# A change to a kernel

A Trainium2 kernel in raw Bass. Each change is traced through the code before it is run; then its result is given, and at the end why.

## The inputs

From the reference program:

~~~python
D_MODEL = 1024
BATCH = 1
SEQ = 512
DEPTH = 1
DEC_BATCH = 1
DEC_SEQ = 64
PAST_LEN = 512
CHUNK = 64
HEAD_DIM = 64
SWA_HEADS = 8
SWA_KV_HEADS = 2
SWA_GROUP = SWA_HEADS // SWA_KV_HEADS
WINDOW = 128
WINDOW_CHUNKS = WINDOW // CHUNK
SB_HEADS = 8
SB_BLOCK = 128
N_BUCKETS = 32
MAX_DISTANCE = 128
D_FF = 4 * D_MODEL
EPS = 1e-6
NEG_INF = -1e30
SWA_Q = SWA_HEADS * HEAD_DIM
SWA_KV = SWA_KV_HEADS * HEAD_DIM
SB_W = SB_HEADS * HEAD_DIM
D_IN = SWA_Q + 2 * SWA_KV + 3 * SB_W + 2 * D_MODEL
SPLITS = (SWA_Q, SWA_Q + SWA_KV, SWA_Q + 2 * SWA_KV, SWA_Q + 2 * SWA_KV + SB_W,
          SWA_Q + 2 * SWA_KV + 2 * SB_W, SWA_Q + 2 * SWA_KV + 3 * SB_W)
kernel_name = "streaming_swa_sink_stickbreak_hybrid_step"
_drawn_inputs = setup_inputs
def setup_inputs(seed: int = 0) -> dict:
    key = jax.random.key(seed)
    ks = jax.random.split(key, 20)
    f = jnp.float32
    def nrm(k, shape, scale):
        return jax.random.normal(k, shape, f) * scale
    swa_cache = min(WINDOW, PAST_LEN)
    return {
        "x_prompt": nrm(ks[0], (BATCH, SEQ, D_MODEL), 1.0),
        "x_sample": nrm(ks[1], (DEC_BATCH, DEC_SEQ, D_MODEL), 1.0),
        "cache_swa_k": nrm(ks[2], (DEPTH, DEC_BATCH, swa_cache, SWA_KV_HEADS, HEAD_DIM), 1.0),
        "cache_swa_v": nrm(ks[3], (DEPTH, DEC_BATCH, swa_cache, SWA_KV_HEADS, HEAD_DIM), 1.0),
        "cache_sb_k": nrm(ks[4], (DEPTH, DEC_BATCH, PAST_LEN, SB_HEADS, HEAD_DIM), 1.0),
        "cache_sb_v": nrm(ks[5], (DEPTH, DEC_BATCH, PAST_LEN, SB_HEADS, HEAD_DIM), 1.0),
        "rel_bias_table": nrm(ks[6], (N_BUCKETS, SWA_HEADS), 0.1),
        "g_norm1": 1.0 + nrm(ks[7], (DEPTH, D_MODEL), 0.05),
        "w_in": nrm(ks[8], (DEPTH, D_MODEL, D_IN), D_MODEL ** -0.5),
        "swa_sinks": nrm(ks[9], (DEPTH, SWA_HEADS), 0.5),
        "w_proj_a": nrm(ks[10], (DEPTH, SWA_Q, D_MODEL), SWA_Q ** -0.5),
        "w_proj_b": nrm(ks[11], (DEPTH, SB_W, D_MODEL), SB_W ** -0.5),
        "w_out": nrm(ks[12], (DEPTH, D_MODEL, D_MODEL), D_MODEL ** -0.5),
        "g_norm2": 1.0 + nrm(ks[13], (DEPTH, D_MODEL), 0.05),
        "w_up": nrm(ks[14], (DEPTH, D_MODEL, D_FF), D_MODEL ** -0.5),
        "w_down": nrm(ks[15], (DEPTH, D_FF, D_MODEL), D_FF ** -0.5),
        "g_final": 1.0 + nrm(ks[16], (D_MODEL,), 0.05),
    }
def setup_inputs(seed=0):
    import zlib
    import numpy as np
    out = dict(_drawn_inputs(seed))
    spreads = {}
    factors = {'cache_sb_k': 2.857, 'rel_bias_table': 8.0, 'swa_sinks': 8.0}
    for name, (base, spread) in spreads.items():
        noise = np.random.default_rng([zlib.crc32(name.encode()), seed]).standard_normal(out[name].shape)
        drawn = base * np.exp(spread * noise) if base else spread * noise
        out[name] = __import__('jax').numpy.asarray(drawn.astype(out[name].dtype))
    for name, factor in factors.items():
        out[name] = (out[name] * factor).astype(out[name].dtype)
    return out
~~~

## The kernel

This version passes the check below. Parts that the changes do not touch are left out, as marked.

~~~python
from contextlib import ExitStack
import numpy as np
import concourse.bass as bass
from concourse import mybir
F32 = mybir.dt.float32
F32R = mybir.dt.float32r
BF16 = mybir.dt.bfloat16
I32 = mybir.dt.int32
ALU = mybir.AluOpType
ACT = mybir.ActivationFunctionType
P = 128
D = 1024
KT = D // P
SEQ, NEW = 512, 64
TOK = SEQ + NEW
# ... lines 16 to 27 left out
NB, RELS = 32, 384
# ... lines 29 to 32 left out
def build(nc, x_prompt, x_sample, cache_swa_k, cache_swa_v, cache_sb_k, cache_sb_v, rel_table, g1, w_in, sinks,
          w_pa, w_pb, w_out, g2, w_up, w_down, gf, consts, onehot, y_prompt, y_sample, p_swa_k, p_swa_v,
          p_sb_k, p_sb_v, s_swa_k, s_swa_v, s_sb_k, s_sb_v):
    with ExitStack() as ctx:
        def sem(name):
            return ctx.enter_context(nc.semaphore(name))
# ... lines 39 to 51 left out
        a_hi = keep("a_hi", [P, KT, TOK], F32R)
        top[0] += 32
        a_lo = keep("a_lo", [P, KT, TOK], F32R)
# ... lines 55 to 58 left out
        ident = keep("ident", [P, P])
# ... lines 60 to 63 left out
        smask = keep("smask", [P, 4 * NEW], BF16)
        gcol = keep("gcol", [P, 2 * KT])
        qscale = keep("qscale", [P, QKV])
        nsink = keep("nsink", [P, SWH])
        ones1 = keep("ones1", [P, 1])
        ss = keep("ss", [P, 8])
        rtok = keep("rtok", [P, 8])
        corr = keep("corr", [P, 8])
        negm = keep("negm", [P, 2, 2])
        snk = keep("snk", [P, 2, 2])
        den = keep("den", [P, 2, 2])
        rden = keep("rden", [P, 2, 2])
        wk = -(-top[0] // 64) * 64
        def work(name, shape, off, dt=F32):
            return at(name, shape, dt, wk + off)
        qkvT = work("qkvT", [P, QKV, TOK], 0)
        sp_hi = work("sp_hi", [P, SBW], 32288, F32R)
        sp_lo = work("sp_lo", [P, SBW], 37920, F32R)
        oa_hi = work("oa_hi", [P, 4, TOK], 43584, F32R)
        oa_lo = work("oa_lo", [P, 4, TOK], 52832, F32R)
        gate = work("gate", [P, KT, TOK], 43584)
        m_a = work("m_a", [P, KT, TOK], 62080)
        ob_hi = work("ob_hi", [P, 4, TOK], 80512, F32R)
        ob_lo = work("ob_lo", [P, 4, TOK], 89760, F32R)
        sp = work("sp", [P, SBW], 8192)
        obt = work("obt", [P, SEQ], 98976)
        cV = work("cV", [P, 4, 512], 0)
        k_st = [at("k_st0", [P, SEQ], F32R, xoff + 10240), at("k_st1", [P, SEQ], F32R, xoff + 12288)]
        q_hi = [at("q_hi0", [P, SEQ], F32R, xoff + 14336), work("q_hi1", [P, SEQ], 0, F32R)]
        q_lo = [at("q_lo0", [P, SEQ], F32R, xoff + 16384), work("q_lo1", [P, SEQ], 2048, F32R)]
        v_st = work("v_st", [P, TT, 2, 2, HD], 4096, F32R)
        vR = at("vR", [P, TT + 1, 512], F32, xoff)
        cKT = at("cKT", [P, 4, PAST], F32, xoff + 10240)
        qa_st = at("qa_st", [P, 2, 4, TOK], F32R, xoff)
        kR = work("kR", [P, TT + 1, 512], 80512)
        ckR = work("ckR", [P, 4, 512], 90784)
        bias = work("bias", [P, SWH, 2 * P], 62080)
        s_sw = work("s_sw", [P, 2, 2, 2 * P], 70272)
        pT_hi = work("pT_hi", [P, 2, 4, P], 74368, F32R)
        pT_lo = work("pT_lo", [P, 2, 4, P], 34592, F32R)
        ka_hi = work("ka_hi", [P, KVH, KEYS], 80512, F32R)
        ka_lo = work("ka_lo", [P, KVH, KEYS], 86144, F32R)
        va_st = work("va_st", [P, 6, KVH, 2, HD], 91808, F32R)
        vaR = work("vaR", [P, 3, P], 97952)
        kaR = work("kaR", [P, 2, P], 99488)
        ckaR = work("ckaR", [P, P], 100512)
        frow = work("frow", [SWH, RELS], 95136)
        oneh = work("oneh", [NB, RELS], 97184)
        table = work("table", [NB, SWH], 99232)
        x_rows = work("x_rows", [P, TT + 1, D], 62080)
        junk = work("junk", [P, D], 82560)
# ... lines 115 to 121 stand in the diff
        F_hi = at("F_hi", [P, 7, 4, HALF], F32R, aoff)
        F_lo = work("F_lo", [P, 7, 4, HALF], 36896, F32R)
        up_t = work("up_t", [P, 2, TOK], 69248)
        up_f = work("up_f", [P, 2, TOK], 73856)
        T_f = work("T_f", [P, 4, HALF], 78464)
        S_f = work("S_f", [P, 4, 4, P], 83072)
        sq = work("sq", [P, 2, TOK], 83072)
        gf_b = work("gf_b", [P, D], 91296)
        rrep2 = work("rrep2", [P, TT + 1, P], 95392)
        sq_sum = work("sq_sum", [P, TOK], 97952)
        x_out = work("x_out", [P, TT + 1, D], 0)
        sq2 = work("sq2", [P, 2, TOK], 20512)
        pan = ctx.enter_context(nc.psum_tensor("pan", [P, 2, 2, 512], F32))
        att = ctx.enter_context(nc.psum_tensor("att", [P, 4, 512], F32))
        x_spill = nc.dram_tensor("x_spill", [P, KT, TOK], F32, kind="Internal").ap()
        rel_rows = nc.dram_tensor("rel_rows", [SWH, RELS], F32, kind="Internal").ap()
        toep = nc.dram_tensor("toep", [P, SWH, RELS], F32, kind="Internal").ap()
        raw_in = [sem("raw_in0"), sem("raw_in1")]
        w_hi_ready, w_lo_ready = sem("w_hi_ready"), sem("w_lo_ready")
        tile_out = sem("tile_out")
        tile_taken = sem("tile_taken")
        x_in, xs_in = [sem("x_in%d" % q) for q in range(4)], sem("xs_in")
        w_first = [sem("w_first0"), sem("w_first1")]
        xa_ready = sem("xa_ready")
# ... lines 146 to 151 stand in the diff
        ss_ready, ss_out, mean_ready, root_ready, rtok_ready = sem("ss_ready"), sem("ss_out"), sem("mean_ready"), sem("root_ready"), sem("rtok_ready")
        rrep_ready, rms_out, rms_ready = sem("rrep_ready"), sem("rms_out"), sem("rms_ready")
        spilled = sem("spilled")
        frow_out, frow_ready, rows_out, toep_out, bias_in = sem("frow_out"), sem("frow_ready"), sem("rows_out"), sem("toep_out"), sem("bias_in")
        ca_in = sem("ca_in")
        va_out, va_hi = sem("va_out"), sem("va_hi")
        sw_staged, sc_out, max_ready = sem("sw_staged"), sem("sc_out"), sem("max_ready")
        exp_ready, den_ready, rden_ready = sem("exp_ready"), sem("den_ready"), sem("rden_ready")
        qa_ready, bias_ready = sem("qa_ready"), sem("bias_ready")
        qa_hi_ready, ka_hi_ready, pT_split = sem("qa_hi_ready"), sem("ka_hi_ready"), sem("pT_split")
        p_ready, pT_out, pT_ready, swo_out, swo_hi, swo_taken = sem("p_ready"), sem("pT_out"), sem("pT_ready"), sem("swo_out"), sem("swo_hi"), sem("swo_taken")
        krows_out, vrows_out, vrows_ready, krows_ready = sem("krows_out"), sem("vrows_out"), sem("vrows_ready"), sem("krows_ready")
        csb_in, ckT_out, ckT_ready = sem("csb_in"), sem("ckT_out"), sem("ckT_ready")
        z_out, nabs_ready, e_ready, l_ready = sem("z_out"), sem("nabs_ready"), sem("e_ready"), sem("l_ready")
        sp_ready, sp_hi_ready, sp_split, tail_out, a_ready = sem("sp_ready"), sem("sp_hi_ready"), sem("sp_split"), sem("tail_out"), sem("a_ready")
        sbo_out, sbo_hi, sbo_taken = sem("sbo_out"), sem("sbo_hi"), sem("sbo_taken")
        kq_hi_ready, kq_ready, v_hi_ready, v_ready = sem("kq_hi_ready"), sem("kq_ready"), sem("v_hi_ready"), sem("v_ready")
        sp_added = sem("sp_added")
        a_hi_ready, a_split, ob_low, obt_ready = sem("a_hi_ready"), sem("a_split"), sem("ob_low"), sem("obt_ready")
        gate_ready, ma_gated = sem("gate_ready"), sem("ma_gated")
        mf_ready, m_hi_ready, m_ready = sem("mf_ready"), sem("m_hi_ready"), sem("m_ready")
        x_back = sem("x_back")
        sq_ready, sq_added, h2_hi_ready, h2_ready = sem("sq_ready"), sem("sq_added"), sem("h2_hi_ready"), sem("h2_ready")
        uf_ready, u_hi_ready = sem("uf_ready"), sem("u_hi_ready")
        t_part, t_ready, t_hi_ready, forms_ready = sem("t_part"), sem("t_ready"), sem("t_hi_ready"), sem("forms_ready")
        sum_ready, d_hi, pair_lo, s_lo = sem("sum_ready"), sem("d_hi"), sem("pair_lo"), sem("s_lo")
        quarter_lo = sem("quarter_lo")
        prod_out, taken = sem("prod_out"), sem("taken")
        xo_out, xo_ready, gf_in, y_ready_v, y_ready_a = sem("xo_out"), sem("xo_ready"), sem("gf_in"), sem("y_ready_v"), sem("y_ready_a")
        zero_ready, newton = sem("zero_ready"), sem("newton")
        stored = sem("stored")
        def sw_cols(t):
            return slice(0, WIN + NEW) if t == TT else slice(P, 2 * P) if t == 0 else slice(0, 2 * P)
        def sw_first(t):
            return 2 * P - WIN - NEW if t == TT else 0
        def sample_pT(kb, kn):
            return att[0:kn, 2, kb * 256:kb * 256 + 256].rearrange("p (e n) -> p e n", e=2)[:, :, 0:NEW]
        def proj_tile(n):
            return 4 * (n // 4) + 2 * (n % 2) + (n // 2) % 2
        def halves(ap):
            return ap.rearrange("p (h t) -> p h t", h=2)
        def pan_out(buf):
            return pan[:, buf, :, 0:HALF]
        def att_wide(pair):
            return att[:, 2 * pair:2 * pair + 2, :].rearrange("p b n -> p (b n)")[:, 0:TOK]
        ACT_X = (1, 3)
        DVE_X = tuple(k for k in range(KT) if k not in ACT_X)
        def x_bank(k):
            return att[:, k % 3, :]
        def landed(slot, count):
            return count - 32 if slot == 0 else count
# ... lines 203 to 215 left out
        V_BANKS = (att[:, 3], pan[:, 1, 0], pan[:, 1, 1], att[:, 3], att[:, 3])
# ... lines 217 to 236 left out
        def _(sp_):
# ... lines 238 to 248 left out
            def x_piece(q):
                cols = slice(q * 2 * P, (q + 1) * 2 * P)
                sp_.dma_start(x_rows[:, 0:TT, cols], x_prompt.rearrange("(t p) d -> p t d", p=P)[:, :, cols]).then_inc(x_in[q], 16)
# ... lines 252 to 271 left out
            sp_.wait_ge(frow_ready, 1)
# ... lines 273 to 275 left out
            sp_.dma_start(toep, rel_rows.unsqueeze(0).to_broadcast([P, SWH, RELS])).then_inc(toep_out, 16)
# ... lines 277 to 279 left out
            sp_.dma_start(bias[:], bass.AP(toep.tensor, P - 1, [[SWH * RELS - 1, P], [RELS, SWH], [1, 2 * P]])).then_inc(bias_in, 16)
# ... lines 281 to 375 left out
                own, other = slice(q * HD, (q + 1) * HD), slice((1 - q) * HD, (2 - q) * HD)
                nc.gpsimd.tensor_tensor(q_lo[q][own], qkvT[own, i + QB, 0:SEQ], q_hi[q][own].bitcast(F32), ALU.subtract)
                nc.gpsimd.tensor_tensor(k_st[q][other], qkvT[own, i + KB, 0:SEQ], k_st[q][own].bitcast(F32), ALU.subtract)
                nc.gpsimd.tensor_tensor(q_lo[q][other], qkvT[own, i + QB, 0:SEQ], q_hi[q][own].bitcast(F32), ALU.subtract).then_inc(kq_ready, 1)
                pool.wait_ge(kq_ready, i * 2 + (q + 1))
            with pool.Fori(0, 5) as b:
                split_body(b, range(4))
            split_body(5, (0, 1, 2))
            stage_low(0, 0, w_lo_ready, first_panel(5) + 3)
            split_body(5, (3,))
            stage_low(0, 1, w_lo_ready, first_panel(5) + 4)
            def unit_splits(b, stage=True):
                for q in range(2):
                    if q:
                        pool.wait_ge(a_split, b * 6 - 30)
                    split_body(b, (2 * q, 2 * q + 1))
                    if stage:
                        stage_low(b - 5, q, w_lo_ready, first_panel(b) + 2 * q + 2)
            unit_splits(6)
            with pool.Fori(7, 9) as b:
                unit_splits(b)
            unit_splits(9, stage=False)
            with pool.Fori(10, 12) as b:
                for j in range(4):
                    split(slot4(j), 1 - j // 2, j % 2, first_panel(b) + j + 1)
            def up_splits(c):
                for n in range(8):
                    split(slot4(n % 4), 1 - n // 2 % 2, n % 2, up_panel(c, n) + 1)
            def quarter_splits(c, p):
                rs = 1 - p % 2
                pool.wait_ge(d_hi, c * 20 + (5 * p + 1))
                for half in (slice(0, 4), slice(4, KT)):
                    nc.gpsimd.tensor_tensor(w_lo[:, 2, half, :], raw[:, rs, half, 0:P], w_hi[:, 2, half, :].bitcast(F32), ALU.subtract).then_inc(pair_lo, 1)
                pool.wait_ge(d_hi, c * 20 + (5 * p + 3))
                nc.gpsimd.tensor_tensor(w_lo[:, 0, 0:4, :], raw[:, rs, 4:8, P:2 * P], w_hi[:, 0, 0:4, :].bitcast(F32), ALU.subtract).then_inc(pair_lo, 1)
            with pool.Fori(0, 3) as c:
                up_splits(c)
                quarter_splits(c, 0)
            up_splits(3)
            for p in range(4):
                quarter_splits(3, p)
        @block.scalar
        def _(act):
            def round_w(panel, j, loads):
                act.wait_ge(raw_in[1 - j // 2], landed(1 - j // 2, loads * 32))
                act.wait_ge(tile_out, 2 * panel - 6)
                nc.scalar.activation(w_hi[:, slot4(j), :, :], raw[:, 1 - j // 2, :, (j % 2) * P:(j % 2 + 1) * P],
                                     ACT.Copy).then_inc(w_hi_ready, 1)
            def round_at(n):
                act.wait_ge(raw_in[n // 2 % 2], landed(n // 2 % 2, (n // 4 + 1) * 32))
                act.wait_ge(tile_out, 2 * n - 6)
# ... lines 427 to 435 stand in the diff
            def squares(n, t):
                w = width(t)
                if n == 0:
                    act.wait_ge(xs_in, 16)
                elif n == 1:
                    for q in range(4):
                        act.wait_ge(x_in[q], 16)
                if n:
                    act.wait_ge(ss_ready, n)
                nc.scalar.activation(junk[0:w, :], x_rows[0:w, t, :], ACT.Square, accum_out=ss[0:w, t:t + 1]).then_inc(ss_ready, 1)
            def round_first(h):
                act.wait_ge(w_first[h], 16)
                nc.scalar.activation(w_hi[:, 0:2, 4 * h:4 * h + 4, :], raw[:, 0, 4 * h:4 * h + 4, :].rearrange("p k (j n) -> p j k n", j=2),
                                     ACT.Copy).then_inc(w_hi_ready, 1)
            for k in range(KT):
                act.wait_ge(xT_out, k + 1)
                nc.scalar.activation(a_hi[:, k, 0:SEQ], x_bank(k), ACT.Copy, scale=gcol[:, k:k + 1]).then_inc(h_hi_ready, 1)
                if k in ACT_X:
                    nc.scalar.activation(xT[:, k, 0:SEQ], x_bank(k), ACT.Copy).then_inc(xa_ready, 1)
                if k == 0:
                    act.wait_ge(xs_scaled, 1)
                    nc.scalar.activation(a_hi[:, :, SEQ:TOK], xs_g[:], ACT.Copy).then_inc(xs_hi, 1)
                    round_first(0)
                elif k == 4:
                    nc.scalar.activation(xT[:, :, SEQ:TOK], att[:, 3, :].rearrange("p (k n) -> p k n", k=KT), ACT.Copy).then_inc(xs_ready, 1)
                elif k == 2:
                    round_first(1)
            squares(0, TT)
            act.wait_ge(frow_out, 1)
            nc.scalar.activation(frow[:], att[0:SWH, 3, 0:RELS], ACT.Copy).then_inc(frow_ready, 1)
            act.wait_ge(raw_in[1], 32)
            nc.scalar.activation(w_hi[:, 2, :, :], raw[:, 1, :, 0:P], ACT.Copy).then_inc(w_hi_ready, 1)
            for t in range(TT):
                squares(t + 1, t)
            act.wait_ge(mean_ready, 1)
            nc.scalar.activation(rtok[:, 0:TT + 1], ss[:, 0:TT + 1], ACT.Sqrt).then_inc(root_ready, 1)
            nc.scalar.activation(w_hi[:, 3, :, :], raw[:, 1, :, P:2 * P], ACT.Copy).then_inc(w_hi_ready, 1)
            act.preload_act_table_set("natural_log_exp_and_others")
            def qa_high(f):
                act.wait_ge(tile_taken, 2 * (2 + f) + 2)
                for e in range(2):
                    own = slice(e * HD, (e + 1) * HD)
                    last = nc.scalar.activation(qa_st[own, e, f, :], qkvT[own, QA + f, :], ACT.Copy)
                last.then_inc(qa_hi_ready, 1)
            round_at(4)
            act.wait_ge(tile_taken, 2)
            for e in range(KVH):
                own = slice(e * HD, (e + 1) * HD)
                for half in (slice(0, HD), slice(HD, P)):
                    nc.scalar.activation(ka_hi[half, e, 0:SEQ], qkvT[own, KA, 0:SEQ], ACT.Copy)
                    last = nc.scalar.activation(ka_hi[half, e, SEQ + WIN:], qkvT[own, KA, SEQ:TOK], ACT.Copy)
# ... lines 487 to 625 left out
            for n in range(KT):
                act.wait_ge(mf_ready, n + 1)
                nc.scalar.activation(a_hi[:, proj_tile(n), :], mg[:, n % 2, 1, :], ACT.Copy).then_inc(m_hi_ready, 1)
                if n % 2:
                    round_next(9, n // 2)
            for n in range(KT):
                act.wait_ge(tile_taken, 2 * (first_panel(10) + n) + 2)
                nc.scalar.activation(h_hi[:, n, :], xT[:, n, :], ACT.Copy, scale=gcol[:, KT + n:KT + n + 1]).then_inc(h2_hi_ready, 1)
# ... lines 634 to 642 left out
            def pair_high(c, p, step):
# ... lines 644 to 647 left out
                elif step == 1:
                    act.wait_ge(sum_ready, c * 16 + (4 * p + 2))
                    nc.scalar.activation(w_hi[:, 3, :, :], S_f[:, 0:2, :, :].rearrange("p s j n -> p (s j) n"), ACT.Copy).then_inc(d_hi, 1)
                elif step == 2:
# ... lines 652 to 674 left out
                for step, done in enumerate((2, 4, 6, 7)):
                    act.wait_ge(prod_out, c * 28 + (7 * p + done))
                    if p < 3:
                        pair_high(c, p + 1, step)
                    else:
                        round_up(c + 1, step)
            act.preload_act_table(ACT.Sqrt)
            for n in range(8):
                up_tile(0, n, norm=n == 0)
            with act.Fori(0, 3) as c:
                for p in range(4):
                    down_pair(c, p)
                for n in range(8):
                    up_tile(c + 1, n)
            act.preload_act_table(ACT.Sqrt)
            def square(b, tile, cols, taken_by, added):
                act.wait_ge(taken, TAKEN0 + taken_by)
                if added:
                    act.wait_ge(sq_added, added)
                nc.scalar.activation(sq2[:, b, cols], xT[:, tile, cols], ACT.Square).then_inc(sq_ready, 1)
            for p in range(3):
                if p:
                    for b in range(2):
                        square(b, 2 * p - 2 + b, slice(0, TOK), 7 * (12 + p) - 1 + b, 11 + 2 * p - 4 + b + 1 if p > 1 else None)
                down_pair(3, p)
            for b in range(2):
                square(b, 4 + b, slice(0, TOK), 7 * 15 - 1 + b, 14 + b)
            square(0, 6, EARLY, 7 * 15 + 4, 16)
            square(1, 7, EARLY, 7 * 15 + 5, 17)
            square(1, 7, LATE, 7 * 15 + 6, None)
            root(3, slice(0, 2))
            def scale(t, cols):
                return nc.scalar.activation(x_out[:, t, cols], x_out[:, t, cols], ACT.Copy, scale=rtok[:, t:t + 1])
            act.wait_ge(rtok_ready, 3)
            act.wait_ge(xo_ready, 10)
            scale(0, slice(0, D // 2))
            square(0, 6, LATE, 7 * 15 + 7, None)
            scale(0, slice(D // 2, D)).then_inc(y_ready_a, 1)
            root(4, slice(2, TT + 1))
            act.wait_ge(rtok_ready, 4)
            act.wait_ge(xo_ready, 12)
            scale(3, slice(0, D)).then_inc(y_ready_a, 1)
            act.wait_ge(y_ready_a, 2)
            act.dma_start(y_prompt[3 * P:4 * P, :], x_out[:, 3, :]).then_inc(stored, 16)
        @block.vector
        def _(dve):
            nc.vector.memset(mask2[:], 0.0).then_inc(warm_ready, 1)
            nc.vector.memset(ss[:], 1.0).then_inc(zero_ready, 1)
            nc.vector.memset(ones1[:], 1.0).then_inc(taken, TAKEN0)
            for first, last_, value in ((0, 4, SCALE), (4, 6, 1.0), (6, 10, SCALE), (10, QKV, 1.0)):
                nc.vector.memset(qscale[:, first:last_], value)
# ... lines 726 to 731 stand in the diff
                nc.vector.memset(mask2[:, 0:P], NEG)
                nc.vector.tensor_copy(mask2[:, P:2 * P], cst[:, P:2 * P])
                for h in range(4):
                    nc.vector.tensor_copy(smask[:, h * NEW:(h + 1) * NEW], cst[:, 2 * P:2 * P + NEW])
                nc.vector.tensor_scalar(nsink[:], nsink[:], -1.0, None, ALU.mult).then_inc(consts_ready, 1)
# ... lines 737 to 755 stand in the diff
                take_x(k)
            def token_rms(n, spread=True, cols=slice(0, TT + 1)):
                dve.wait_ge(root_ready, n)
                nc.vector.reciprocal(rtok[:, cols], rtok[:, cols]).then_inc(newton, 1)
                dve.wait_ge(newton, 3 * n - 2)
                nc.vector.scalar_tensor_tensor(out=corr[:, cols], in0=rtok[:, cols], scalar=-0.5, in1=rtok[:, cols],
                                               op0=ALU.mult, op1=ALU.mult).then_inc(newton, 1)
                dve.wait_ge(newton, 3 * n - 1)
                nc.vector.tensor_tensor(corr[:, cols], corr[:, cols], ss[:, cols], ALU.mult).then_inc(newton, 1)
                dve.wait_ge(newton, 3 * n)
                nc.vector.scalar_tensor_tensor(out=rtok[:, cols], in0=corr[:, cols], scalar=1.5, in1=rtok[:, cols],
                                               op0=ALU.add, op1=ALU.mult).then_inc(rtok_ready, 1)
                dve.wait_ge(rtok_ready, n)
                if spread:
                    out = (rrep, rrep2)[n - 1]
                    nc.vector.tensor_copy(out[:], rtok[:, 0:TT + 1].unsqueeze(2).to_broadcast([P, TT + 1, P])).then_inc(rrep_ready, 1)
                    dve.wait_ge(rms_out, n)
                    nc.vector.tensor_copy(rms[:], att_wide(0)).then_inc(rms_ready, 1)
                    dve.wait_ge(rms_ready, n)
            constants()
            dve.wait_ge(ss_ready, TT + 1)
            nc.vector.tensor_scalar(ss[:, 0:TT + 1], ss[:, 0:TT + 1], 1.0 / D, EPS, ALU.mult, ALU.add).then_inc(mean_ready, 1)
            token_rms(1)
            def take_qkv(panel, tile, buf, bank=None):
                dve.wait_ge(tile_out, 2 * panel + 2)
                nc.vector.scalar_tensor_tensor(out=halves(qkvT[:, tile, :]), in0=pan_out(buf) if bank is None else bank, scalar=qscale_of(tile),
                                               in1=halves(rms[:]), op0=ALU.mult, op1=ALU.mult).then_inc(tile_taken, 2)
            def qscale_of(tile):
                return qscale[:, bass.ds(tile, 1)] if not isinstance(tile, int) else qscale[:, tile:tile + 1]
            def qa_low(f):
                dve.wait_ge(qa_hi_ready, f + 1)
                for e in range(2):
                    own, other = slice(e * HD, (e + 1) * HD), slice((1 - e) * HD, (2 - e) * HD)
                    last = nc.vector.tensor_tensor(qa_st[other, e, f, :], qkvT[own, QA + f, :], qa_st[own, e, f, :].bitcast(F32), ALU.subtract)
                last.then_inc(qa_ready, 1)
            take_qkv(0, KA, 0)
            take_qkv(1, VA, 1)
            take_qkv(2, QA, 0, att[:, 2:4, 0:HALF])
            dve.wait_ge(consts_ready, 1)
            dve.wait_ge(ka_hi_ready, 1)
            for n in range(KVH):
                own = slice(n * HD, (n + 1) * HD)
                for half in (slice(0, HD), slice(HD, P)):
                    nc.vector.tensor_tensor(ka_lo[half, n, 0:SEQ], qkvT[own, KA, 0:SEQ], ka_hi[own, n, 0:SEQ].bitcast(F32), ALU.subtract)
                    nc.vector.tensor_tensor(ka_lo[half, n, SEQ + WIN:], qkvT[own, KA, SEQ:TOK], ka_hi[own, n, SEQ + WIN:].bitcast(F32), ALU.subtract)
            dve.wait_ge(rows_out, 16)
            dve.wait_ge(va_out, 1)
            new_v, cache_k, prompt_v = att[0:NEW, 1, 0:P], att[:, 1, 3 * P:4 * P], att[:, 0, :]
            for n in range(KVH):
                for half in (slice(0, HD), slice(HD, P)):
# ... lines 806 to 979 left out
            for i in range(4):
                for q in range(2):
# ... lines 982 to 1007 left out
                    elif q and i in (1, 2):
                        gate_m(4 * i - 4)
            take_ob(3, 1)
            def m_low(n):
                dve.wait_ge(m_hi_ready, n + 1)
                nc.vector.tensor_tensor(a_lo[:, proj_tile(n), :], mg[:, n % 2, 1, :], a_hi[:, proj_tile(n), :].bitcast(F32),
# ... lines 1014 to 1026 left out
            for n in range(KT):
# ... lines 1028 to 1030 left out
                nc.vector.scalar_tensor_tensor(out=h_lo[:, n, :], in0=xT[:, n, :], scalar=gcol[:, KT + n:KT + n + 1],
# ... lines 1032 to 1100 left out
            def up_phase(c):
                for n in range(8):
# ... lines 1103 to 1108 left out
                    elif n == 5:
                        low_12(c, 0)
                    elif n == 6:
# ... lines 1112 to 1118 left out
            def take_1(c, p):
                take(c, p, 1, 2 * p, low, pan[:, p % 2, 0, 0:HALF])
            def down_pair(c, p, rows_1=None, rows_2=None, samples=None, adds=None):
                bank_a, bank_c = pan[:, p % 2, 0, 0:HALF], pan[:, p % 2, 1, 0:HALF]
# ... lines 1123 to 1204 left out
            last_a, last_c = pan[:, 1, 0, 0:HALF], pan[:, 1, 1, 0:HALF]
# ... lines 1206 to 1242 left out
            nc.vector.tensor_tensor(x_out[0:NEW, TT, 6 * P:D], pan[0:NEW, 0, 0, 0:2 * P], gf_b[0:NEW, 6 * P:D], ALU.mult).then_inc(xo_ready, 1)
            token_rms(4, spread=False, cols=slice(2, TT + 1))
            dve.wait_ge(xo_ready, 12)
            for t in (2, 4):
                scale_rows(t)
        @block.tensor
        def _(pe):
            def mm3(out, wh, wl, xh, xl, first, last):
                for n, (w, x) in enumerate(((wh, xh), (wh, xl), (wl, xh))):
                    for h in range(2):
                        got = nc.tensor.matmul(out[:, h, 0:HALF], w, x[:, h * HALF:(h + 1) * HALF],
                                               start=first and n == 0, stop=last and n == 2)
                return got
            def panel(number, slot, buf, hi, lo, ks=range(KT), part=(0, KT), ready=None, taken=True, out=None):
                if part[0] == 0:
                    pe.wait_ge(w_lo_ready, number + 1)
                    if taken:
                        pe.wait_ge(tile_taken, 2 * number - 2)
                for n in range(*part):
                    k = ks[n]
                    if ready:
                        pe.wait_ge(ready[0], ready[1] + n + 1)
                    got = mm3(pan[:, buf, :, :] if out is None else out, w_hi[:, slot, k, :], w_lo[:, slot, k, :], hi[:, k, :], lo[:, k, :], n == 0, n == KT - 1)
                if part[1] == KT:
                    got.then_inc(tile_out, 2)
            def half_panel(number, c2, slot, hi, lo, last=None, middle=None):
                if c2 == 0:
                    pe.wait_ge(w_lo_ready, number + 1)
                pe.wait_ge(tile_taken, 2 * number - 1 + c2)
                for k in range(4):
                    if middle and k == 2:
                        middle()
                    if last and k == 3:
                        pe.wait_ge(*last)
                    got = mm3(pan[:, c2, :, :], w_hi[:, slot, 4 * c2 + k, :], w_lo[:, slot, 4 * c2 + k, :], hi[:, k, :], lo[:, k, :], k == 0, k == 3)
                got.then_inc(tile_out, 1)
            pe.wait_ge(warm_ready, 1)
            def on_zeros(n):
                for _ in range(n):
                    nc.tensor.matmul(pan[:, 0, 0, 0:2 * P], mask2[:, 0:P], mask2[:], start=True, stop=True)
            on_zeros(24)
            def x_out_tile(k):
                if k - 3 in ACT_X:
                    pe.wait_ge(h_ready, k - 2)
                elif k >= 3:
                    pe.wait_ge(xT_ready, DVE_X.index(k - 3) + 1)
                for t in range(TT):
                    got = nc.tensor.transpose(x_bank(k)[:, t * P:(t + 1) * P], x_rows[:, t, k * P:(k + 1) * P], ident[:])
                got.then_inc(xT_out, 1)
            def first_step(k):
                pe.wait_ge(h_ready, k + 1)
                for j in range(2):
                    for x in (a_hi, a_lo):
# ... lines 1296 to 1326 stand in the diff
                for k in range(KT):
                    for h in range(2):
                        got = nc.tensor.matmul(pan[:, j, h, 0:HALF], w_lo[:, j, k, :], a_hi[:, k, h * HALF:(h + 1) * HALF], start=False, stop=k == KT - 1)
                got.then_inc(tile_out, 2)
            def spread_rms(n, rep):
                pe.wait_ge(rrep_ready, n)
                for t in range(TT + 1):
                    w = width(t)
                    got = nc.tensor.matmul(att_wide(0)[:, t * P:t * P + w], rep[0:w, t, :], ident[0:w, 0:w], start=True, stop=True)
# ... lines 1336 to 1341 stand in the diff
            pe.wait_ge(tile_taken, 4)
            pe.wait_ge(rms_ready, 1)
            pe.wait_ge(ca_in, 32)
            for t in range(TT):
                nc.tensor.transpose(att[:, 0, t * P:(t + 1) * P], qkvT[:, VA, t * P:(t + 1) * P], ident[:])
            nc.tensor.transpose(att[0:NEW, 1, 0:P], qkvT[:, VA, SEQ:TOK], ident[:])
            nc.tensor.transpose(att[:, 1, P:2 * P], qkvT[:, KA, SEQ - P:SEQ], ident[:])
            nc.tensor.transpose(att[0:NEW, 1, 2 * P:3 * P], qkvT[:, KA, SEQ:TOK], ident[:])
            nc.tensor.transpose(att[:, 1, 3 * P:4 * P], ckaR[:], ident[:]).then_inc(va_out, 1)
            for n in range(3, 6):
                panel(n, n % 4, n % 2, a_hi, a_lo)
            def scores(g):
                pair, t, r = g // 5, SW_ORDER[g % 5], g % 2
                k0 = KEYS - 2 * P if t == TT else 0 if t == 0 else (t - 1) * P
                if g >= 2:
                    pe.wait_ge(max_ready, g - 1)
                if g % 5 == 0:
                    pe.wait_ge(qa_ready, pair + 1)
                for e in range(2):
                    for part in (ka_hi, ka_lo):
                        got = nc.tensor.matmul(att[0:width(t), r, e * 256:(e + 1) * 256], qa_st[:, e, pair, t * P:t * P + width(t)],
                                               part[:, pair // 2, k0:k0 + 256], start=part is ka_hi, stop=part is ka_lo)
                got.then_inc(sc_out, 1)
            def key_blocks(t):
                return [(0, TT, P), (1, TT + 1, NEW)] if t == TT else [(1, 0, P)] if t == 0 else [(0, t - 1, P), (1, t, P)]
            def transpose_p(g):
                t, r = SW_ORDER[g % 5], g % 2
                w = width(t)
                pe.wait_ge(p_ready, g + 1)
                if g:
                    pe.wait_ge(pT_split, g)
                for kb, _, kn in key_blocks(t):
                    for e in range(2):
                        c = (2 * kb + e) * P
                        got = nc.tensor.transpose(att[0:kn, 2, c:c + w], s_sw[0:w, r, e, kb * P:kb * P + kn], ident[0:w, 0:w])
                got.then_inc(pT_out, 1)
            def values(g):
                t, r = SW_ORDER[g % 5], g % 2
                pe.wait_ge(pT_split, g + 1)
                if g:
                    pe.wait_ge(swo_taken, g)
                terms = [(*block, *parts) for block in key_blocks(t) for parts in ((0, pT_hi), (0, pT_lo), (1, pT_hi))]
                for m, (kb, vt, kn, v_part, p_part) in enumerate(terms):
                    got = nc.tensor.matmul(att[0:HD, 3, 0:256].rearrange("p (e n) -> p e n", e=2)[:, :, 0:width(t)],
                                           va_st[0:kn, vt, g // 10, v_part, :], p_part[0:kn, r, 2 * kb:2 * kb + 2, 0:width(t)],
                                           start=m == 0, stop=m == len(terms) - 1)
                got.then_inc(swo_out, 1)
            def fill(before, steps):
                for step in range(before, before + steps):
                    n, k = 7 + step // KT, step % KT
                    panel(n, n % 4, n % 2, a_hi, a_lo, part=(k, k + 1))
# ... lines 1393 to 1395 left out
            panel(6, 2, 0, a_hi, a_lo)
# ... lines 1397 to 1404 left out
            def rows(first, t, bank, count):
                n = width(t)
                for f in range(4):
                    got = nc.tensor.transpose(bank[0:n, f * P:(f + 1) * P], qkvT[:, first + f, t * P:t * P + n], ident[:])
# ... lines 1409 to 1416 left out
            def cache_k(j):
# ... lines 1418 to 1421 left out
                for k in range(4):
                    got = nc.tensor.transpose(att[:, 2 + j % 2, k * P:(k + 1) * P], ckR[:, k, j * P:(j + 1) * P], ident[:])
                got.then_inc(ckT_out, 1)
            for n, steps in ((15, ((k_rows, 0), (k_rows, 1), None, (k_rows, 2), (k_rows, 3))),
                             (16, ((k_rows, 4), None, (cache_k, 0), (cache_k, 1))),
                             (17, ((cache_k, 2), (cache_k, 3), None))):
                panel(n, n % 4, n % 2, a_hi, a_lo, part=(0, 4))
                for step in steps:
                    if step is None:
                        panel(n, n % 4, n % 2, a_hi, a_lo, part=(4, KT))
# ... lines 1432 to 1521 left out
            with pe.Fori(0, 4) as i:
                for q in range(2):
# ... lines 1524 to 1528 left out
                    panel(number, slot4(2 * q), 0, a_hi, a_lo)
                    panel(number + 1, slot4(2 * q + 1), 1, a_hi, a_lo, part=(0, 4))
                    tails(u, PROMPT_ORDER, prompt_tails,
                          before_last=lambda: panel(number + 1, slot4(2 * q + 1), 1, a_hi, a_lo, part=(4, 6)))
                    panel(number + 1, slot4(2 * q + 1), 1, a_hi, a_lo, part=(6, KT))
# ... lines 1534 to 1547 left out
            for j in range(4):
                panel(first_panel(10) + j, slot4(j), j % 2, a_hi, a_lo, ks=[proj_tile(n) for n in range(KT)], ready=(m_ready, 0) if j == 0 else None)
            for j in range(4):
                panel(first_panel(11) + j, slot4(j), j % 2, a_hi, a_lo)
# ... lines 1552 to 1571 left out
            def down_pair(c, p, rows_1=None, rows_2=None, samples=None):
# ... lines 1573 to 1586 left out
                bank_a, bank_c = pan[:, p % 2, 0, 0:HALF], pan[:, p % 2, 1, 0:HALF]
# ... lines 1588 to 1643 left out
            def x_rows_out(p, b):
# ... lines 1645 to 1647 left out
                for t in range(TT):
                    got = nc.tensor.transpose(att[:, 3 - b, t * P:(t + 1) * P], xT[:, 2 * p + b, t * P:(t + 1) * P], ident[:])
                got.then_inc(xo_out, 1)
            def x_samples_out(p):
                pe.wait_ge(xo_ready, 3 * p + 1)
                for b in range(2):
                    got = nc.tensor.transpose(att[0:NEW, 3, b * P:(b + 1) * P], xT[:, 2 * p + b, SEQ:TOK], ident[:])
# ... lines 1655 to 1658 left out
            last_a, last_c = pan[:, 1, 0, 0:HALF], pan[:, 1, 1, 0:HALF]
# ... lines 1660 to 1663 left out
            def last_rows(half, bank, tiles=(0, 1)):
                for t in range(2):
                    for b in tiles:
                        got = nc.tensor.transpose(bank[:, (2 * t + b) * P:(2 * t + b + 1) * P], xT[:, 6 + b, (2 * half + t) * P:(2 * half + t + 1) * P], ident[:])
# ... lines 1668 to 1708 left out
            for b in range(2):
                got = nc.tensor.transpose(pan[0:NEW, 0, 0, b * P:(b + 1) * P], xT[:, 6 + b, SEQ:TOK], ident[:])
            got.then_inc(xo_out, 1)
def bucket_onehot():
    rel = np.arange(RELS) - (2 * P - 1)
# ... lines 1714 to 1722 left out
def kernel(**inputs):
# ... lines 1724 to 1727 left out
    arrays = {
# ... lines 1729 to 1731 left out
        "rel_table": x["rel_bias_table"], "g1": x["g_norm1"][0], "w_in": x["w_in"][0], "sinks": x["swa_sinks"][0],
        "w_pa": x["w_proj_a"][0], "w_pb": x["w_proj_b"][0], "w_out": x["w_out"][0], "g2": x["g_norm2"][0],
# ... lines 1734 to 1747 left out
~~~

## The check

Each version is built for the chip and then run in the instruction-level simulator with its race detector on. The run must end, and the outputs must be finite and agree with the reference within bounds. A version can fail by a data race, a semaphore race, a deadlock, NaN or inf, wrong values, a read of memory that it has not written, or a refusal by the build. The simulator fills memory that was never written with NaN and refuses most reads of bytes that still belong to an earlier tile.

## Change 1, to the kernel above

~~~diff
--- before.py
+++ after.py
@@ -115,7 +115,8 @@
         xs_g = work("xs_g", [P, KT, NEW], 36896)
         rrep = work("rrep", [P, TT + 1, P], 86656)
         cst = work("cst", [P, 320], 89216)
-        grow = work("grow", [2 * KT, P], 99360)
+        grow = work("grow", [KT, P], 99360)
+        grow2 = work("grow2", [KT, P], 99872)
         mg = work("mg", [P, 2, 2, TOK], 0)
         h_hi = work("h_hi", [P, KT, TOK], 0, F32R)
         h_lo = work("h_lo", [P, KT, TOK], 18464, F32R)
@@ -146,6 +147,7 @@
         warm_ready, xs_out, xs_scaled, xs_hi, hs_ready, xs_ready = (sem("warm_ready"), sem("xs_out"), sem("xs_scaled"), sem("xs_hi"),
                                                                     sem("hs_ready"), sem("xs_ready"))
         ident_in, grow_in, const_in = sem("ident_in"), sem("grow_in"), sem("const_in")
+        grow2_in = sem("grow2_in")
         consts_ready = sem("consts_ready")
         gcol_out, gcol_ready = sem("gcol_out"), sem("gcol_ready")
         xT_out, xT_ready, h_hi_ready, h_ready = sem("xT_out"), sem("xT_ready"), sem("h_hi_ready"), sem("h_ready")
@@ -427,9 +429,9 @@
                 nc.scalar.activation(w_hi[:, n % 4, :, :], raw[:, n // 2 % 2, :, (n % 2) * P:(n % 2 + 1) * P], ACT.Copy).then_inc(w_hi_ready, 1)
             def round_next(b, j):
                 round_w(first_panel(b) + 4 + j, j, b + 2 + (j // 2))
+            act.dma_start(grow[:], g1.rearrange("(k p) -> k p", p=P)).then_inc(grow_in, 16)
             act.dma_start(ident[:], consts[:, 0:P]).then_inc(ident_in, 16)
-            act.dma_start(grow[0:KT, :], g1.rearrange("(k p) -> k p", p=P)).then_inc(grow_in, 16)
-            act.dma_start(grow[KT:2 * KT, :], g2.rearrange("(k p) -> k p", p=P)).then_inc(grow_in, 16)
+            act.dma_start(grow2[:], g2.rearrange("(k p) -> k p", p=P)).then_inc(grow2_in, 16)
             act.preload_act_table(ACT.Sqrt)
             act.wait_ge(zero_ready, 1)
             act.wait_ge(gcol_ready, 1)
@@ -726,6 +728,8 @@
             def constants():
                 dve.wait_ge(ident_in, 16)
                 dve.wait_ge(const_in, 4 * 16)
+                dve.wait_ge(frow_ready, 1)
+                nc.vector.tensor_copy(gcol[:, KT:2 * KT], att[:, 3, RELS:RELS + KT]).then_inc(gcol_ready, 1)
                 nc.vector.tensor_copy(suffix[:], cst[:, 0:P])
                 nc.vector.tensor_scalar(prefix[:], cst[:, 0:P], -1.0, -1.0, ALU.mult, ALU.add)
                 nc.vector.tensor_copy(ident_b[:], ident[:])
@@ -737,19 +741,20 @@
             def take_x(k):
                 nc.vector.tensor_copy(xT[:, k, 0:SEQ], x_bank(k)).then_inc(xT_ready, 1)
             dve.wait_ge(gcol_out, 1)
-            nc.vector.tensor_copy(gcol[:], pan[:, 1, 1, 0:2 * KT]).then_inc(gcol_ready, 1)
+            nc.vector.tensor_copy(gcol[:, 0:KT], pan[:, 1, 1, 0:KT]).then_inc(gcol_ready, 1)
             dve.wait_ge(gcol_ready, 1)
             dve.wait_ge(xs_out, 1)
             nc.vector.tensor_tensor(xs_g[:], att[:, 3, :].rearrange("p (k n) -> p k n", k=KT), gcol[:, 0:KT].unsqueeze(2).to_broadcast([P, KT, NEW]),
                                     ALU.mult).then_inc(xs_scaled, 1)
-            dve.wait_ge(xs_hi, 1)
-            nc.vector.tensor_tensor(a_lo[:, :, SEQ:TOK], xs_g[:], a_hi[:, :, SEQ:TOK].bitcast(F32), ALU.subtract).then_inc(hs_ready, 1)
             for k in range(KT):
                 if k in ACT_X:
                     dve.wait_ge(xa_ready, ACT_X.index(k) + 1)
                 dve.wait_ge(h_hi_ready, k + 1)
                 nc.vector.scalar_tensor_tensor(out=a_lo[:, k, 0:SEQ], in0=x_bank(k), scalar=gcol[:, k:k + 1],
                                                in1=a_hi[:, k, 0:SEQ].bitcast(F32), op0=ALU.mult, op1=ALU.subtract).then_inc(h_ready, 1)
+                if k == 0:
+                    dve.wait_ge(xs_hi, 1)
+                    nc.vector.tensor_tensor(a_lo[:, :, SEQ:TOK], xs_g[:], a_hi[:, :, SEQ:TOK].bitcast(F32), ALU.subtract).then_inc(hs_ready, 1)
                 if k in DVE_X and k < KT - 3:
                     take_x(k)
             for k in range(KT - 3, KT):
@@ -1296,31 +1301,34 @@
                         for h in range(2):
                             nc.tensor.matmul(pan[:, j, h, 0:HALF], w_hi[:, j, k, :], x[:, k, h * HALF:(h + 1) * HALF], start=k == 0 and x is a_hi, stop=False)
             pe.wait_ge(ident_in, 16)
+            pe.wait_ge(grow_in, 16)
+            nc.tensor.transpose(pan[:, 1, 1, 0:KT], grow[:], ident[0:KT, 0:KT]).then_inc(gcol_out, 1)
             pe.wait_ge(x_in[0], 16)
             x_out_tile(0)
-            pe.wait_ge(grow_in, 2 * 16)
-            nc.tensor.transpose(pan[:, 1, 1, 0:2 * KT], grow[:], ident[0:2 * KT, 0:2 * KT]).then_inc(gcol_out, 1)
             pe.wait_ge(xs_in, 16)
             for k in range(KT):
                 got = nc.tensor.transpose(att[:, 3, k * NEW:(k + 1) * NEW], x_rows[0:NEW, TT, k * P:(k + 1) * P], ident[0:NEW, 0:NEW])
             got.then_inc(xs_out, 1)
             x_out_tile(1)
             on_zeros(12)
-            pe.wait_ge(x_in[1], 16)
-            x_out_tile(2)
             pe.wait_ge(gcol_ready, 1)
             pe.wait_ge(hs_ready, 1)
             for k in range(KT):
                 if k % 4 == 0:
                     pe.wait_ge(w_hi_ready, k // 4 + 1)
                 first_step(k)
-                if k in (1, 3):
+                if k == 0:
+                    pe.wait_ge(x_in[1], 16)
+                    x_out_tile(2)
+                elif k in (1, 3):
                     pe.wait_ge(x_in[(k + 3) // 2], 16)
                 if k + 3 < KT:
                     x_out_tile(k + 3)
                 elif k == KT - 2:
                     pe.wait_ge(xs_ready, 1)
                     pe.wait_ge(const_in, 4 * 16)
+                    pe.wait_ge(grow2_in, 16)
+                    nc.tensor.transpose(att[:, 3, RELS:RELS + KT], grow2[:], ident[0:KT, 0:KT])
                     nc.tensor.matmul(att[0:SWH, 3, 0:RELS], table[:], oneh[:], start=True, stop=True).then_inc(frow_out, 1)
             for j in range(2):
                 pe.wait_ge(w_lo_ready, j + 1)
@@ -1336,6 +1344,7 @@
                 got.then_inc(rms_out, 1)
             pe.wait_ge(xT_ready, len(DVE_X))
             pe.wait_ge(frow_ready, 1)
+            pe.wait_ge(gcol_ready, 2)
             panel(2, 2, 0, a_hi, a_lo, part=(0, 4), taken=False, out=att[:, 2:4, :])
             spread_rms(1, rrep)
             panel(2, 2, 0, a_hi, a_lo, part=(4, KT), out=att[:, 2:4, :])
~~~

### Trace

1. Hunks in order.
 - Buffers: `grow` becomes [8,128] at work offset 99360; new `grow2` [8,128] at 99872.
 - Semaphore `grow2_in` is added.
 - ACT queue: the `grow` load is issued first, then `ident`, then `grow2`.
 - `constants()` on DVE: waits `frow_ready` 1, copies `att[:, 3, 384:392]` into `gcol[:, 8:16]`, and increments `gcol_ready` a second time.
 - DVE prologue: first gcol copy narrows to 8 columns; the sample `a_lo` subtract moves inside the loop after k = 0.
 - PE: the g1 transpose moves ahead of `x_out_tile(0)`; `x_out_tile(2)` moves behind `first_step(0)`; the g2 transpose goes to bank att 3 at k = 6; a wait `gcol_ready` 2 precedes panel 2.

2. SBUF placement. A row of 128 fp32 is 512 bytes, so `grow` is 99360..99872 and `grow2` is 99872..100384. `table` ends at 99232 + 32 = 99264. `ckaR` starts at 100512, so the cache load into it misses `grow2`. `kaR` spans 99488..100512 and does cover `grow2`. Could `kaR` be written while `grow2` is in use? The transposes that produce the new K rows are `att[:, 1, P:2 * P]` and `att[0:NEW, 1, 2 * P:3 * P]`, issued by PE after panel 2 and announced by `va_out`. The read of `grow2` is earlier on PE, and PE matmuls complete in program order. The lines that write `kaR` are left out; the printed producers place its data after that read. `vaR` 97952..99488 touches only `grow`, read still earlier.

3. Loads. `grow_in` now has one increment of 16, and PE waits 16, the full count of that DMA. `grow2_in` has its own 16 and its own wait. Neither shares a semaphore in flight, so an early partial count, which the Trainium skill's DMA page warns of, cannot pass. Each buffer is written under its own name before its transpose. Shapes: input [8,128], identity [8,8], output [128,8]; legal for both.

4. Early gcol path. PE waits `ident_in` and `grow_in`, writes `pan[:, 1, 1, 0:8]`, increments `gcol_out`. DVE copies it and increments `gcol_ready` to 1. Does another PE write collide with DVE's read of that bank? `on_zeros(12)` writes `pan[:, 0, 0]`, another bank; x tiles use att banks 0..2, samples att 3. The first write to `pan[:, 1, 1]` is `first_step(0)`, behind `pe.wait_ge(gcol_ready, 1)`. Ordered.

5. Moved subtract, run by hand. PE: tile 0 gives `xT_out` 1, samples give `xs_out` 1, tile 1 gives `xT_out` 2, then PE stops at `hs_ready` 1. DVE: gcol, then `xs_g` with `xs_scaled` 1, then k = 0: waits `h_hi_ready` 1. ACT: after `gcol_ready` 1 and `xT_out` 1 it writes a_hi tile 0 (`h_hi_ready` 1), waits `xs_scaled` 1, writes sample columns (`xs_hi` 1), runs `round_first(0)`. DVE increments `h_ready` to 1, waits `xs_hi` 1, writes sample a_lo, `hs_ready` 1, then `take_x(0)`. No link waits on PE beyond tile 1. `first_step` reads all 576 columns, but only after `hs_ready`. It closes.

6. Moved tile 2. `first_step(0)` needs `h_ready` 1 and `w_hi_ready` 1, both from the k = 0 round above. Then `x_in[1]`, tile 2 into bank 2 (first use), `xT_out` 3. ACT at k = 2 now proceeds to `round_first(1)`, giving `w_hi_ready` 2, which PE first needs at `first_step(4)`. Does the changed `elif` lose a wait? At k = 0 tile 3 follows tile 2, columns 384..511, within `x_in[1]`; k = 1 waits `x_in[2]` for tile 4, k = 3 waits `x_in[3]` for tile 6. All four pieces are covered. Tile 3 reuses bank 0 after `xT_ready` 1 (`take_x(0)`); tile 4 reuses bank 1 after `h_ready` 2, which follows `xa_ready` 1. Last, tile 7 reuses bank 1 after `xT_ready` 3, `take_x(4)`. No cycle.

7. g2 transpose into bank att 3, columns 384..391 of 512. Earlier readers of the bank are DVE's `xs_g` multiply and ACT's copy at k = 4. ACT waited `xs_scaled`, so `xs_ready` implies both are done, and PE waits it before the transpose. The table matmul with `start=True` then writes partitions 0..7, columns 0..383. Could it spoil columns 384..391? The Trainium skill's PSUM page says that `first_mm` clears bits over the bank and quadrant, not data, and nothing accumulates onto those columns. The values survive.

8. Readers of that bank. `frow_out` sits on the matmul, after the transpose on PE. ACT reads `att[0:SWH, 3, 0:RELS]`, increments `frow_ready`; DVE waits it before its read, so ACT and DVE do not share the bank at one time. The next PE write is panel 2 into `att[:, 2:4, :]`; a wait on `frow_ready` alone would leave it racing DVE's new copy, and the added `pe.wait_ge(gcol_ready, 2)` closes that. Steps between write only pan banks and x tiles use banks 0..2.

9. Deadlock through `constants()`. DVE reaches it after all eight `h_ready` and all six `xT_ready`. `frow_out` needs `h_ready` 7, `xs_ready`, `const_in` and `grow2_in`; ACT's `frow_ready` needs its k loop, `xs_in` and `frow_out`. `squares(0, TT)` has no `ss_ready` wait. Nothing there needs an increment from `constants()`. PE's wait for 2 comes after it has issued `frow_out`, and `rrep_ready` is not needed until the following `spread_rms`. It resolves.

10. `gcol_ready` as a count. The waits for 1 on ACT, DVE and PE all precede, through `frow_out` and `frow_ready`, the second increment, so only the first can meet them. PE's wait for 2 needs both.

11. Late readers of `gcol[:, 8:16]`: ACT's `h_hi` scale and DVE's `h_lo`. ACT waits `tile_taken`, reached through PE panels issued after the `gcol_ready` 2 wait. DVE's reads lie many PE-to-DVE waits later; its phase consumes h_hi from ACT. The same-engine stale-read hazard that the Trainium skill's VectorE page describes is covered by that PE chain. The first half of gcol is disjoint bytes from the second copy's output, so ACT's earlier scale reads do not meet it.

12. Weighing. No fault was found. The riskiest access is DVE's late read of `att[:, 3, 384:392]`, held between `frow_ready` and PE's `gcol_ready` 2. The unseen writers of `kaR` leave a small remainder. The forecast is a pass.

Verdict before the run: it passes the check (chance of passing: 91 in 100).

### Result

The version passed the check. It also gave the right result on a Trainium2 chip.

## Why change 1 passed

A near version failed with a data race:

~~~text
PsumBankConflict: PSUM bank conflict (core 0): Activation READ(att) and the earlier PE WRITE(att) both use PSUM bank 7, partitions 0-31, and nothing orders them: the earlier instruction is PE instruction #135 and engine Activation is only synchronized with PE instructions through #134.
Prior Instruction I-4086 :  PE Matmult wait:S[grow2_in]>=16 out=[dt.float32@att_set+1920:[[2048, 128], [1, 8]]] in=[dt.float32@ident_56_set:[[128, 8], [1, 8]], dt.float32@grow2_116_set:[[128, 8], [1, 128]]] start_tensor_calc=True stop_tensor_calc=True is_transpose=True tile_size=(32, 128) tile_position=(0, 0)  update:S[gcol_out]++1
[cut]
~~~

From that version to this one:

~~~diff
--- before.py
+++ after.py
@@ -729,5 +729,5 @@
                 dve.wait_ge(ident_in, 16)
                 dve.wait_ge(const_in, 4 * 16)
-                dve.wait_ge(gcol_out, 2)
+                dve.wait_ge(frow_ready, 1)
                 nc.vector.tensor_copy(gcol[:, KT:2 * KT], att[:, 3, RELS:RELS + KT]).then_inc(gcol_ready, 1)
                 nc.vector.tensor_copy(suffix[:], cst[:, 0:P])
@@ -1328,7 +1328,7 @@
                     pe.wait_ge(xs_ready, 1)
                     pe.wait_ge(const_in, 4 * 16)
+                    pe.wait_ge(grow2_in, 16)
+                    nc.tensor.transpose(att[:, 3, RELS:RELS + KT], grow2[:], ident[0:KT, 0:KT])
                     nc.tensor.matmul(att[0:SWH, 3, 0:RELS], table[:], oneh[:], start=True, stop=True).then_inc(frow_out, 1)
-                    pe.wait_ge(grow2_in, 16)
-                    nc.tensor.transpose(att[:, 3, RELS:RELS + KT], grow2[:], ident[0:KT, 0:KT]).then_inc(gcol_out, 1)
             for j in range(2):
                 pe.wait_ge(w_lo_ready, j + 1)
~~~

The riskiest place is PSUM bank `att[:, 3]`, bank 7, which now has two PE writes and then a read by ScalarE and a read by VectorE. Here the `grow2` transpose stands before the table matmul that carries `frow_out`. ACT's `act.wait_ge(frow_out, 1)` therefore covers both writes. DVE's `dve.wait_ge(frow_ready, 1)` puts its copy into `gcol[:, KT:2 * KT]` after ACT's read, and `pe.wait_ge(gcol_ready, 2)` holds panel 2, which writes `att[:, 2:4, :]`, until that copy is done.

In the near version the transpose followed the matmul. ACT was released by the matmul, PE #134 in the message, and read `att` while transpose #135, out at `att_set+1920` (3 × 512 + 384), was unordered. That is the reported conflict, although the columns differ (0 to 383 against 384 to 391). DVE's `gcol_out` wait there also left its read unordered with ACT's. This second pair is likely a conflict, but the message does not name it.

The rule is the message's, and the Trainium skill's PSUM page agrees: engines must be kept apart by bank and quadrant, reads against reads included. The transposed values survive the later `start=True` because it clears bits, not data.

The trace in hindsight. Steps 7 and 8 decided it: the transpose sits ahead of the matmul carrying `frow_out`, `frow_ready` separates ACT from DVE, and `gcol_ready` 2 holds back panel 2. Recounted: `grow2` 99872 to 100384, `kaR` 99488 to 100512, `frow_out` after `h_ready` 7, tile 7 after `xT_ready` 3. Step 2 rests on left-out lines for the writers of `kaR`; step 11 rests partly on left-out lines before the `h_lo` read. The simulator pass settles both doubts for the checker, and the separate chip run gave the right result.

To carry over. When a second PE write is added to a PSUM bank that another engine reads, check that the increment releasing the reader sits on the last write, on a later PE matmul, transpose or drain, or on another engine's instruction behind a wait for such an increment, and that readers on different engines are ordered by bank and quadrant even where their columns are disjoint.
